# A change to a kernel

A Trainium2 kernel in Tile. Each change is traced through the code before it is run; then its result is given, and at the end why.

## The inputs

From the reference program:

~~~python
D_MODEL = 2048
BATCH = 1
SEQ = 512
DEPTH = 1
CHUNK = 64
Q_BLOCK = 128
N_MIXERS = 3
RMS_EPS = 1e-6
SB_HEADS = 16
SB_HEAD_DIM = D_MODEL // SB_HEADS
HG_HEADS = 16
HG_KEY_DIM = D_MODEL // HG_HEADS
HG_VAL_DIM = D_MODEL // HG_HEADS
HG_WIDTH = HG_HEADS * HG_KEY_DIM
MLA_HEADS = 16
MLA_NOPE = 128
MLA_ROPE = 64
MLA_V = 128
MLA_Q_RANK = 768
MLA_KV_RANK = 512
ROPE_THETA = 10000.0
D_FF = 4 * D_MODEL
kernel_name = "hybrid_stickbreak_hgrn2_mla_stream"
_drawn_inputs = setup_inputs
def setup_inputs(seed: int = 0) -> dict:
    key = jax.random.key(seed)
    ks = jax.random.split(key, 20)
    n_sb, n_hg, n_mla = _n_layers_of(0), _n_layers_of(1), _n_layers_of(2)
    def w(k, shape, fan_in):
        return jax.random.normal(k, shape, jnp.float32) * (fan_in ** -0.5)
    def gain(k, shape):
        return 1.0 + 0.02 * jax.random.normal(k, shape, jnp.float32)
    return {
        "x": jax.random.normal(ks[0], (BATCH, SEQ, D_MODEL), jnp.float32),
        "positions": jnp.broadcast_to(jnp.arange(SEQ, dtype=jnp.int32), (BATCH, SEQ)),
        "norm_mix": gain(ks[1], (DEPTH, D_MODEL)),
        "norm_mlp": gain(ks[2], (DEPTH, D_MODEL)),
        "final_norm": gain(ks[3], (D_MODEL,)),
        "sb_w_qkv": w(ks[4], (n_sb, D_MODEL, 3 * SB_HEADS * SB_HEAD_DIM), D_MODEL),
        "sb_w_o": w(ks[5], (n_sb, SB_HEADS * SB_HEAD_DIM, D_MODEL), SB_HEADS * SB_HEAD_DIM),
        "hg_w_in": w(ks[6], (n_hg, D_MODEL, 3 * HG_WIDTH + HG_HEADS * HG_VAL_DIM), D_MODEL),
        "hg_lb_logits": 0.5 * jax.random.normal(ks[7], (DEPTH, HG_WIDTH), jnp.float32),
        "hg_g_norm": gain(ks[8], (n_hg, HG_VAL_DIM)),
        "hg_w_o": w(ks[9], (n_hg, HG_HEADS * HG_VAL_DIM, D_MODEL), HG_HEADS * HG_VAL_DIM),
        "mla_w_dkv": w(ks[10], (n_mla, D_MODEL, MLA_Q_RANK + MLA_KV_RANK + MLA_ROPE), D_MODEL),
        "mla_q_norm": gain(ks[11], (n_mla, MLA_Q_RANK)),
        "mla_kv_norm": gain(ks[12], (n_mla, MLA_KV_RANK)),
        "mla_w_uq": w(ks[13], (n_mla, MLA_Q_RANK, MLA_HEADS * (MLA_NOPE + MLA_ROPE)), MLA_Q_RANK),
        "mla_w_ukv": w(ks[14], (n_mla, MLA_KV_RANK, MLA_HEADS * (MLA_NOPE + MLA_V)), MLA_KV_RANK),
        "mla_w_o": w(ks[15], (n_mla, MLA_HEADS * MLA_V, D_MODEL), MLA_HEADS * MLA_V),
        "mlp_w1": w(ks[16], (DEPTH, D_MODEL, D_FF), D_MODEL),
        "mlp_w2": w(ks[17], (DEPTH, D_FF, D_MODEL), D_FF),
    }
def setup_inputs(seed=0):
    import zlib
    import numpy as np
    out = dict(_drawn_inputs(seed))
    spreads = {}
    factors = {'norm_mix': 3.896, 'norm_mlp': 3.344, 'final_norm': 2.939}
    for name, (base, spread) in spreads.items():
        noise = np.random.default_rng([zlib.crc32(name.encode()), seed]).standard_normal(out[name].shape)
        drawn = base * np.exp(spread * noise) if base else spread * noise
        out[name] = __import__('jax').numpy.asarray(drawn.astype(out[name].dtype))
    for name, factor in factors.items():
        out[name] = (out[name] * factor).astype(out[name].dtype)
    return out
~~~

## The kernel

This version passes the check below.

~~~python
from contextlib import ExitStack
import concourse.bass as bass
import concourse.tile as tile
from concourse import mybir
from concourse._compat import with_exitstack
from concourse.masks import make_identity
F32 = mybir.dt.float32
F32R = mybir.dt.float32r
AF = mybir.ActivationFunctionType
ALU = mybir.AluOpType
PSUM = bass.MemoryType.PSUM
DRAM = bass.MemoryType.DRAM
P = 128
S = 512
D = 2048
DF = 8192
H = 16
NT = S // P
NK = D // P
W = 512
G = 2
EPS = 1e-6
NWARM = 10
class Panel:
    def __init__(self, srcs, nk, acts, weights_still, evac):
        self.srcs = srcs
        self.nk = nk
        self.acts = acts
        self.weights_still = weights_still
        self.evac = evac
@with_exitstack
def trunk_kernel(
    ctx: ExitStack,
    tc: tile.TileContext,
    x: bass.AP,
    x_t: bass.AP,
    g_mix: bass.AP,
    g_mlp: bass.AP,
    g_fin: bass.AP,
    w_qkv: bass.AP,
    w_o: bass.AP,
    w_1: bass.AP,
    w_2: bass.AP,
    out: bass.AP,
):
    nc = tc.nc
    const = ctx.enter_context(tc.tile_pool(name="const", bufs=1))
    tp = ctx.enter_context(tc.tile_pool(name="tp", bufs=60))
    wp = ctx.enter_context(tc.tile_pool(name="wp", bufs=6))
    rp = ctx.enter_context(tc.tile_pool(name="rp", bufs=2))
    acc_a = ctx.enter_context(tc.tile_pool(name="acc_a", bufs=4, space=PSUM))
    dram = ctx.enter_context(tc.tile_pool(name="dram", bufs=1, space=DRAM))
    h_dram = {(tb, n): dram.tile([P, W], F32, name=f"h_{tb}_{n}") for tb in range(NT) for n in range(4)}
    a_dram = {(name, u, i): dram.tile([P, 2, 256], F32, name=f"a{name}_{u}_{i}")
              for name in ("11", "12", "s1", "s4", "s2", "s3", "22") for u in range(DF // 512) for i in range(2)}
    homes = {"more": tp}
    def slot(dt=F32, name="t", pool=None):
        return (pool or tp).tile([P, W], dt, name=name, tag="t")
    def f(ap):
        return ap.bitcast(F32)
    gm = const.tile([P, NK], F32, name="gm")
    gl = const.tile([P, NK], F32, name="gl")
    nc.gpsimd.dma_start(gm, g_mix)
    ones = const.tile([P, P], F32, name="ones")
    nc.vector.memset(ones, 1.0)
    stat = const.tile([P, 64], F32, name="stat")
    nc.scalar.activation(stat[:, 0:1], ones[:, 0:1], AF.Square)
    ident = const.tile([P, P], F32, name="ident")
    make_identity(nc, ident)
    rstd = const.tile([P, NT], F32, name="rstd")
    qs, nqs = stat[:, 12:16], stat[:, 16:20]
    ss_h, ms_h, rho = stat[:, 20:36], stat[:, 36:40], stat[:, 40:44]
    cond, nrho = stat[:, 4:8], stat[:, 8:12]
    ss_f = stat[:, 44:64]
    fin = const.tile([P, 5 * NT], F32, name="fin")
    tmp = const.tile([P, 12], F32, name="tmp")
    def rsqrt(dst, v, t0, t1):
        nc.scalar.activation(t0, v, AF.Sqrt)
        nc.vector.reciprocal(t0, t0)
        nc.vector.tensor_tensor(out=t1, in0=t0, in1=t0, op=ALU.mult)
        nc.vector.tensor_tensor(out=t1, in0=t1, in1=v, op=ALU.mult)
        nc.vector.tensor_scalar(out=t1, in0=t1, scalar1=-0.5, scalar2=1.5, op0=ALU.mult, op1=ALU.add)
        nc.vector.tensor_tensor(out=dst, in0=t0, in1=t1, op=ALU.mult)
    panels, pieces = [], []
    state = {"dma": 0, "split": 0}
    raws, splits = {}, {}
    def add_panel(p):
        panels.append(p)
        p.first_piece = len(pieces)
        for g in range(p.nk // G):
            pieces.append((p, g))
    def halves(i):
        return [slice(j, j + 1) for j in range(G)] if i == 0 else [slice(0, G)]
    def load(n):
        while state["dma"] < min(n, len(pieces)):
            i = state["dma"]
            p, g = pieces[i]
            raw = rp.tile([P, G, W], F32, name="raw", tag="raw")
            at = 0
            for w, r0, c0, width in p.srcs:
                src = w[r0 + g * G * P : r0 + (g + 1) * G * P, c0 : c0 + width]
                src = src.rearrange("(j p) n -> p j n", p=P)
                for js in halves(i):
                    nc.sync.dma_start(raw[:, js, at : at + width], src[:, js, :])
                at += width
            raws[i] = raw
            state["dma"] += 1
    def split(n):
        while state["split"] < min(n, len(pieces)):
            i = state["split"]
            load(i + 1)
            raw = raws.pop(i)
            hi = wp.tile([P, G, W], F32R, name="whi", tag="w")
            lo = wp.tile([P, G, W], F32R, name="wlo", tag="w")
            for js in halves(i):
                nc.scalar.copy(hi[:, js, :], raw[:, js, :])
                nc.vector.tensor_tensor(
                    out=lo[:, js, :], in0=raw[:, js, :], in1=f(hi[:, js, :]), op=ALU.subtract)
            splits[i] = [(hi[:, j, :], lo[:, j, :]) for j in range(G)]
            state["split"] += 1
    def mm3(ps, a, b, start, stop, goes_on=False):
        nc.tensor.matmul(ps, lhsT=a[0], rhs=b[0], start=start, stop=False, skip_group_check=goes_on)
        nc.tensor.matmul(ps, lhsT=a[0], rhs=b[1], start=False, stop=False, skip_group_check=goes_on)
        nc.tensor.matmul(ps, lhsT=a[1], rhs=b[0], start=False, stop=stop, skip_group_check=goes_on)
    def ahead(i):
        split(i + 1)
        load(i + 4)
        split(i + 3)
    def run(p, pool, step=None, steps=1, behind=None):
        banks = [pool.tile([P, W], F32, name=f"acc{b}", tag="acc") for b in range(4)]
        ng = p.nk // G
        for g in range(ng):
            i = p.first_piece + g
            ahead(i)
            if behind and g == ng - 1:
                behind()
            parts = splits.pop(i)
            for b in range(4):
                if step is not None and b % (4 // steps) == 4 // steps - 1:
                    step()
                for j in range(G):
                    k = g * G + j
                    act = p.acts(k)
                    ca = slice(b * P, (b + 1) * P)
                    hi, lo = parts[j]
                    if p.weights_still:
                        a = (hi[:, ca], lo[:, ca])
                        m = act
                    else:
                        a = (act[0][:, ca], act[1][:, ca])
                        m = (hi, lo)
                    mm3(banks[b], a, m, k == 0, k == p.nk - 1)
                if g == ng - 1:
                    p.evac(b, banks[b])
    xT = {}
    o_in = [{} for _ in range(4)]
    qT, kT, vv = {}, {}, {}
    def evac_v(grp):
        def go(tb, ps):
            hi, lo = slot(F32R, "vhi"), slot(F32R, "vlo")
            nc.scalar.activation(hi, ps, AF.Copy, scale=rstd[:, tb : tb + 1])
            nc.vector.scalar_tensor_tensor(
                out=lo, in0=ps, scalar=rstd[:, tb : tb + 1], in1=f(hi), op0=ALU.mult, op1=ALU.subtract)
            vv[grp, tb] = (hi, lo)
        return go
    own = {}
    units = []
    behind = []
    def evac_qk(pair):
        def go(b, ps):
            h = 2 * pair + b % 2
            if b < 2:
                hi, lo = slot(F32R, "qhi"), slot(F32R, "qlo")
                nc.scalar.copy(hi, ps)
                nc.vector.tensor_tensor(out=lo, in0=ps, in1=f(hi), op=ALU.subtract)
                qT[h] = (hi, lo)
            else:
                t, hi, lo = slot(F32, "kt"), slot(F32R, "khi"), slot(F32R, "klo")
                nc.vector.tensor_tensor(out=t, in0=ps, in1=own["rstd_bc"], op=ALU.mult)
                nc.scalar.copy(hi, t)
                nc.vector.tensor_tensor(out=lo, in0=t, in1=f(hi), op=ALU.subtract)
                kT[h] = (hi, lo)
            if b == 3:
                units.extend((hh, qb) for hh in (2 * pair, 2 * pair + 1) for qb in range(NT))
        return go
    hn = {}
    mixes = {}
    half_in = {}
    mixed = {}
    def evac_o(c, q):
        def go(p, m, ps):
            th, nh, sign, last = SINK[p]
            tb, n = 2 * th + m, 2 * q + nh
            if (tb, n) not in hn:
                hn[tb, n] = slot(F32, "h")
                nc.scalar.copy(hn[tb, n], ps)
            else:
                t = hn[tb, n]
                nc.vector.tensor_tensor(out=t, in0=t, in1=ps, op=ALU.add if sign > 0 else ALU.subtract)
            t = hn[tb, n]
            if not last:
                return
            if c == 0:
                nc.gpsimd.dma_start(t, x[tb * P : (tb + 1) * P, n * W : (n + 1) * W], accum_op=ALU.add)
                return
            nc.sync.dma_start(h_dram[tb, n], t)
            if q == 0:
                square_h(tb, n, t)
            if m:
                if q:
                    half_ready(th, n)
                elif p == 6:
                    condition()
                    for nn in range(2):
                        for h in range(2):
                            half_ready(h, nn)
        return go
    def square_h(tb, n, t):
        junk = slot(F32, "junk")
        nc.scalar.activation(junk, t, AF.Square, accum_out=ss_h[:, tb * 4 + n : tb * 4 + n + 1])
    def square_late(tb, n):
        t = slot(F32, "h", homes["more"])
        nc.sync.dma_start(t, h_dram[tb, n])
        nc.scalar.activation(t, t, AF.Square, accum_out=ss_h[:, tb * 4 + n : tb * 4 + n + 1])
    def half_ready(th, n):
        pairs = (2 * n, 2 * n + 1)
        side.append(lambda: scale_h(th, n))
        for kp in pairs:
            side.append(lambda kp=kp: turn_h(th, kp))
        if th == 0:
            for kp in pairs:
                if kp < 4:
                    mixes[kp] = mix_h(kp)
                side.append(mixes[kp % 4][kp // 4])
        elif n < 2:
            side.extend(mixes[kp][5] for kp in pairs)
        else:
            rest = [[mixes[kp - 4][i] for kp in pairs] for i in (2, 3, 4, 6)]
            if n == 3:
                owed[:] = rest
            else:
                ends = [theirs + mine for mine, theirs in zip(rest, owed)]
                side.extend(t for tasks in ends for t in tasks)
    owed = []
    def scaled_split(ps, g, k):
        hi, lo = slot(F32R, "thi"), slot(F32R, "tlo")
        nc.scalar.activation(hi, ps, AF.Copy, scale=g[:, k : k + 1])
        nc.vector.scalar_tensor_tensor(
            out=lo, in0=ps, scalar=g[:, k : k + 1], in1=f(hi), op0=ALU.mult, op1=ALU.subtract)
        return hi, lo
    def condition():
        v = tmp[:, 0:4]
        by_n = ss_h.rearrange("p (b n) -> p b n", n=4)
        nc.vector.tensor_tensor(out=v, in0=by_n[:, :, 0], in1=by_n[:, :, 1], op=ALU.add)
        nc.vector.tensor_scalar(out=v, in0=v, scalar1=2.0 / D, scalar2=EPS, op0=ALU.mult, op1=ALU.add)
        nc.scalar.activation(v, v, AF.Sqrt)
        nc.vector.reciprocal(cond, v)
    def token_scales():
        sums, t0 = tmp[:, 8:12], tmp[:, 4:8]
        nc.vector.tensor_reduce(
            out=sums, in_=ss_h.rearrange("p (b n) -> p b n", n=4), axis=mybir.AxisListType.X, op=ALU.add)
        nc.vector.tensor_scalar(out=ms_h, in0=sums, scalar1=1.0 / D, scalar2=EPS, op0=ALU.mult, op1=ALU.add)
        nc.vector.tensor_tensor(out=t0, in0=cond, in1=cond, op=ALU.mult)
        nc.vector.tensor_tensor(out=t0, in0=t0, in1=ms_h, op=ALU.mult)
        nc.vector.reciprocal(rho, t0)
        nc.vector.tensor_scalar(out=nrho, in0=rho, scalar1=-1.0, scalar2=None, op0=ALU.mult)
    hs = {}
    def scale_h(th, n):
        for tb in (2 * th, 2 * th + 1):
            hs[tb, n] = slot(F32, "hs")
            if n > 1 and tb % 2:
                nc.vector.tensor_scalar(
                    out=hs[tb, n], in0=hn[tb, n], scalar1=cond[:, tb : tb + 1], scalar2=None, op0=ALU.mult)
            else:
                nc.scalar.activation(hs[tb, n], hn[tb, n], AF.Copy, scale=cond[:, tb : tb + 1])
    def turn_h(th, kp):
        n, jj = kp // 2, kp % 2
        tag = "at" if jj else "ot"
        if th == 0:
            tag = "z"
        ps = att_ps.tile([P, 2, 256], F32, name="ht", tag=tag, bufs=2 if tag == "z" else 1)
        for i in range(2):
            c = slice((2 * jj + i) * P, (2 * jj + i + 1) * P)
            for m in range(2):
                nc.tensor.transpose(out=ps[:, i, m * P : (m + 1) * P], in_=hs[2 * th + m, n][:, c], identity=ident)
        t = slot(F32, "hin").rearrange("p (i q) -> p i q", q=256)
        for i in range(2):
            nc.scalar.activation(t[:, i, :], ps[:, i, :], AF.Copy, scale=gl[:, 2 * kp + i : 2 * kp + i + 1])
        half_in[th, kp] = t
    def operand(name):
        pool = homes["more"] if name in ("22h", "22l") else tp
        return slot(F32R, name, pool).rearrange("p (i q) -> p i q", q=256)
    def mix_tasks(blocks, keep):
        got = {}
        def part(name, a):
            hi, lo = operand(name + "h"), operand(name + "l")
            nc.scalar.copy(hi, a)
            nc.vector.tensor_tensor(out=lo, in0=a, in1=f(hi), op=ALU.subtract)
            keep(name, hi, lo)
        def mix(name, a, b, op, over=None):
            got[name] = over if over is not None else slot(F32, "mix").rearrange("p (i q) -> p i q", q=256)
            nc.vector.tensor_tensor(out=got[name], in0=a, in1=b, op=op)
        def s1():
            mix("s1", blocks(1, 0), blocks(1, 1), ALU.subtract)
            part("s1", got["s1"])
        def s4():
            mix("s2", got["s1"], blocks(0, 0), ALU.subtract, got["s1"])
            mix("s4", blocks(0, 1), got["s2"], ALU.add, blocks(0, 1))
            part("s4", got["s4"])
        def s3():
            mix("s3", blocks(0, 0), blocks(1, 0), ALU.subtract)
            part("s3", got["s3"])
        return [lambda: part("11", blocks(0, 0)), lambda: part("12", blocks(0, 1)), s1, s4,
                lambda: part("s2", got["s2"]), s3, lambda: part("22", blocks(1, 1))]
    def mix_h(jp):
        def keep(name, hi, lo):
            mixed.setdefault(name, {})[jp] = (hi, lo)
        return mix_tasks(lambda th, kh: half_in[th, jp + 4 * kh], keep)
    def mix_a(u, done):
        def keep(name, *parts):
            for i, t in enumerate(parts):
                nc.sync.dma_start(a_dram[name, u, i], f(t))
        return mix_tasks(lambda th, kh: done[th, kh], keep)
    def mix_o(g):
        def keep(name, hi, lo):
            mixed.setdefault(name, {})["o", g] = (hi, lo)
        return mix_tasks(lambda th, kh: o_in[g][th, kh], keep)
    def load_a(c, names):
        for name in names:
            for pl in range(2):
                parts = (operand(name + "h"), operand(name + "l"))
                for i, t in enumerate(parts):
                    nc.sync.dma_start(f(t), a_dram[name, 2 * c + pl, i])
                mixed[name][c, pl] = parts
    ORDER = (
        ("11", "a", "x", (0, 1)),
        ("12", "c", "z", None),
        ("s1", "a", "y", "b"),
        ("s4", "b", "y", (0, 1)),
        ("s2", "a", "x", "c"),
        ("s3", "b", "x", None),
        ("22", "a", "x", None),
    )
    FIRST = {"a": (0, 0), "b": (1, 1), "c": (1, 0)}
    class Unit:
        def __init__(self, block, jn, width, evac):
            self.block, self.jn, self.width, self.evac = block, jn, width, evac
            self.raw, self.acc = {}, {}
        def fetch(self, chain):
            for pc in range(2):
                pool, tag = {"a": (homes["r"], "ra"), "b": (homes["r"], "rb"), "c": (rp, "raw")}[chain]
                t = pool.tile([P, self.jn, self.width], F32, name=tag, tag=tag,
                              bufs={"a": 4, "b": 2, "c": 2}[chain])
                nc.sync.dma_start(t, self.block(*FIRST[chain], pc))
                self.raw[chain, pc] = t
    units2 = []
    order = []
    ready = {}
    done = {"split": 0, "run": 0}
    def split2(upto):
        while done["split"] < min(upto, len(order)):
            i = done["split"]
            n, p = order[i]
            u, (_, chain, _, more) = units2[n], ORDER[p]
            parts = []
            for pc in range(2):
                raw = u.raw[chain, pc]
                hi = wp.tile([P, u.jn, u.width], F32R, name="whi", tag="w")
                lo = wp.tile([P, u.jn, u.width], F32R, name="wlo", tag="w")
                nc.scalar.copy(hi, raw)
                nc.vector.tensor_tensor(out=lo, in0=raw, in1=f(hi), op=ALU.subtract)
                parts.append((hi, lo))
                if more == "c" and n <= NO:
                    nc.gpsimd.dma_start(raw, u.block(*FIRST["c"], pc), accum_op=ALU.add)
                elif more == "b" and n == NO:
                    nc.gpsimd.dma_start(raw, u.block(*FIRST["b"], pc), accum_op=ALU.add)
                elif more in ("b", "c"):
                    nc.vector.tensor_tensor(out=raw, in0=raw, in1=u.raw[more, pc], op=ALU.add)
                elif more:
                    nc.gpsimd.dma_start(raw, u.block(*more, pc), accum_op=ALU.add)
            ready[i] = parts
            done["split"] += 1
            for number, chain, ahead_by in ((1 if n == NO else 4, "c", 1), (5, "b", 1), (6, "a", 2)):
                if p == number and n + ahead_by < len(units2):
                    units2[n + ahead_by].fetch(chain)
    side = []
    def run2(count, pools, pace=1, step=None):
        for _ in range(count):
            i = done["run"]
            done["run"] += 1
            un, p = order[i]
            u, still = units2[un], NO <= un < END1
            n = 256 if still else W
            left, _, name, _ = ORDER[p]
            split2(i + 2)
            parts = ready.pop(i)
            fresh = (name, 0) not in u.acc
            for s in range(2):
                if fresh:
                    u.acc[name, s] = pools[name].tile([P, W], F32, name="acc2", tag="acc")
                ps = u.acc[name, s][:, 0:n]
                cs = slice(s * P, (s + 1) * P)
                for j in range(2 * u.jn):
                    hi, lo = (t[:, j % u.jn, :] for t in parts[j // u.jn])
                    ah, al = (t[:, j % 2, :] for t in mixed[left][u.key(j)])
                    start, stop = fresh and j == 0, j == 2 * u.jn - 1
                    if still:
                        mm3(ps, (hi[:, cs], lo[:, cs]), (ah, al), start, stop, True)
                    else:
                        mm3(ps, (ah[:, cs], al[:, cs]), (hi, lo), start, stop, True)
                u.evac(p, s, ps)
                if step:
                    step()
                for _ in range(pace):
                    if side:
                        go = side.pop(0)
                        if go:
                            go()
            if (un, p) in afterwards:
                afterwards[un, p]()
    afterwards = {}
    def evac_1(u):
        got, done = {}, {}
        tasks = mix_a(u, done)
        def tile_of(name):
            if name not in got:
                pool = homes["more"] if name == "y1" else tp
                got[name] = slot(F32, name, pool).rearrange("p (i q) -> p i q", q=256)
            return got[name]
        def store(t, th, kh):
            nc.scalar.activation(t, t, AF.Square)
            done[th, kh] = t
            if (th, kh) == (1, 0):
                side.extend([tasks[2], None, tasks[3], None, None, tasks[4], None, tasks[5], None])
            else:
                side.append(tasks[{(0, 0): 0, (0, 1): 1, (1, 1): 6}[th, kh]])
        def go(p, s, ps):
            if p == 0:
                nc.scalar.copy(tile_of("p1")[:, s, :], ps)
            elif p == 1:
                c = tile_of("p1")
                nc.vector.tensor_tensor(out=c[:, s, :], in0=ps, in1=c[:, s, :], op=ALU.add)
                if s:
                    nc.scalar.activation(c, c, AF.Relu)
                    store(c, 0, 0)
            elif p == 2:
                nc.scalar.copy(tile_of("y1")[:, s, :], ps)
            elif p == 3:
                got["y", s] = ps
            elif p == 4:
                c = tile_of("u2")
                nc.scalar.copy(c[:, s, :], ps)
                nc.vector.tensor_tensor(out=c[:, s, :], in0=got["y", s], in1=c[:, s, :], op=ALU.subtract)
                if s:
                    nc.scalar.activation(c, c, AF.Relu)
                    store(c, 0, 1)
            elif p == 5:
                c = tile_of("y1")
                nc.vector.tensor_tensor(out=c[:, s, :], in0=c[:, s, :], in1=ps, op=ALU.subtract)
                if s:
                    nc.scalar.activation(c, c, AF.Relu)
                    store(c, 1, 1)
            elif p == 6:
                c = tile_of("c21")
                nc.scalar.activation(c[:, s, :], ps, AF.Relu)
                if s:
                    store(c, 1, 0)
        return go
    SINK = ((0, 0, 1, False), (0, 0, 1, True), (1, 1, 1, False), (0, 1, 1, False), (0, 1, -1, True), (1, 1, -1, True),
            (1, 0, 1, True))
    def evac_2(c, q):
        def go(p, m, ps):
            th, nh, sign, last = SINK[p]
            tb, n = 2 * th + m, 2 * q + nh
            t = hn[tb, n]
            by = (rho if sign > 0 else nrho)[:, tb : tb + 1]
            nc.vector.scalar_tensor_tensor(out=t, in0=ps, scalar=by, in1=t, op0=ALU.mult, op1=ALU.add)
            if last and c == NC2 - 1:
                final(tb, n)
        return go
    def final(tb, n):
        t = hn[tb, n]
        ends = 3 if tb < 2 else 2
        at = tb * 5 + (4 if n == ends else n)
        junk = slot(F32, "junk")
        nc.scalar.activation(junk, t, AF.Square, accum_out=ss_f[:, at : at + 1])
        if n != ends:
            nc.gpsimd.tensor_tensor(out=t, in0=t, in1=g_bc[n], op=ALU.mult)
        if n == 5 - ends:
            base = fin[:, tb : tb + 1]
            nc.vector.tensor_reduce(
                out=base, in_=ss_f[:, tb * 5 : tb * 5 + 4], axis=mybir.AxisListType.X, op=ALU.add)
            nc.vector.tensor_scalar(out=base, in0=base, scalar1=1.0 / D, scalar2=EPS, op0=ALU.mult, op1=ALU.add)
        if n == ends:
            finish(tb)
    g_bc = {}
    def load_h(ns):
        for n in ns:
            for tb in range(NT):
                hn[tb, n] = slot(F32, "h")
                nc.sync.dma_start(hn[tb, n], h_dram[tb, n])
    def load_gain():
        for n in range(4):
            g_bc[n] = slot(F32, "gain")
            nc.scalar.dma_start(g_bc[n], g_fin[:, n * W : (n + 1) * W].broadcast_to([P, W]))
            nc.gpsimd.tensor_scalar(out=g_bc[n], in0=g_bc[n], scalar1=-0.5, scalar2=None, op0=ALU.mult)
        nc.vector.memset(ss_f, 0.0)
    def first_weights():
        units2[0].fetch("c")
        split2(1)
    def finish(tb):
        ends = 3 if tb < 2 else 2
        base, v, t0, t1, r = (fin[:, 4 * i + tb : 4 * i + tb + 1] for i in range(5))
        last = ss_f[:, tb * 5 + 4 : tb * 5 + 5]
        nc.scalar.activation(t0, last, AF.Sqrt, scale=1.0 / D, bias=base)
        nc.vector.tensor_scalar(out=v, in0=last, scalar1=1.0 / D, scalar2=base, op0=ALU.mult, op1=ALU.add)
        nc.vector.reciprocal(t0, t0)
        nc.vector.scalar_tensor_tensor(out=t1, in0=t0, scalar=v, in1=t0, op0=ALU.mult, op1=ALU.mult)
        nc.vector.scalar_tensor_tensor(out=r, in0=t1, scalar=-3.0, in1=t0, op0=ALU.add, op1=ALU.mult)
        for n in (ends, 0, 5 - ends, 1):
            y = hn[tb, n]
            if n == ends:
                nc.vector.scalar_tensor_tensor(out=y, in0=y, scalar=r, in1=g_bc[n], op0=ALU.mult, op1=ALU.mult)
            elif n < 2:
                nc.scalar.activation(y, y, AF.Copy, scale=r)
            else:
                nc.vector.tensor_scalar(out=y, in0=y, scalar1=r, scalar2=None, op0=ALU.mult)
            queue = nc.scalar if n < 2 else nc.sync
            queue.dma_start(out[tb * P : (tb + 1) * P, n * W : (n + 1) * W], y)
    x_acts = xT.__getitem__
    qkv_panels = []
    for grp in range(4):
        p = Panel([(w_qkv, 0, 2 * D + grp * W, W)], NK, x_acts, False, evac_v(grp))
        add_panel(p)
        qkv_panels.append(p)
        for pair in (2 * grp, 2 * grp + 1):
            p = Panel([(w_qkv, 0, pair * 256, 256), (w_qkv, 0, D + pair * 256, 256)], NK, x_acts, True, evac_qk(pair))
            add_panel(p)
            qkv_panels.append(p)
    N1 = DF // 512
    NC2 = DF // 1024
    def unit_1(u):
        def block(kh, nh, pc):
            r, c = kh * 1024 + pc * 512, u * 512 + nh * 256
            return w_1[r : r + 512, c : c + 256].rearrange("(j p) n -> p j n", p=P)
        x = Unit(block, 4, 256, evac_1(u))
        x.key = lambda j: j // 2
        return x
    def unit_2(w, c, q, evac, key):
        def block(kh, nh, pc):
            r, cc = 512 * (2 * c + pc) + 256 * kh, 1024 * q + 512 * nh
            return w[r : r + 256, cc : cc + 512].rearrange("(j p) n -> p j n", p=P)
        x = Unit(block, 2, W, evac(c, q))
        x.key = lambda j: key(c, j // 2)
        return x
    NO = 4
    END1 = NO + N1
    units2.extend(unit_2(w_o, c, q, evac_o, lambda c, j: ("o", 2 * c + j)) for c in range(2) for q in range(2))
    units2.extend(unit_1(u) for u in range(N1))
    units2.extend(unit_2(w_2, c, q, evac_2, lambda c, j: (c, j)) for c in range(NC2) for q in range(2))
    order.append((0, 0))
    for un in range(len(units2)):
        if un == NO:
            order.extend([(NO + 1, 0), (NO, 1), (NO + 1, 1)])
        order.extend((un, p) for p in range(1, 5) if (un, p) not in order)
        if un + 1 < len(units2) and un != NO:
            order.append((un + 1, 0))
        order.extend((un, p) for p in range(5, 7))
    attention = ExitStack()
    apool = attention.enter_context(tc.tile_pool(name="ap", bufs=2, side="right"))
    own["first"] = apool.tile([P, S], F32, name="first", tag="first", bufs=1)
    nc.gpsimd.memset(own["first"], 0.0)
    nc.gpsimd.tensor_copy(own["first"][:, 0:P], ident)
    own["rstd_bc"] = apool.tile([P, S], F32, name="rstd_bc", tag="rstd_bc", bufs=1)
    with tc.tile_pool(name="att_ps", bufs=1, space=PSUM) as att_ps:
        with tc.tile_pool(name="xp", bufs=3) as xp:
            sq = xp.tile([P, G, S], F32, name="sq", tag="sq", bufs=1)
            warm = att_ps.tile([P, W], F32, name="warm", tag="z", bufs=2)
            for _ in range(NWARM):
                nc.tensor.matmul(warm[:, 0:P], lhsT=ones, rhs=ones, start=True, stop=True)
            def square(c, xc):
                if c == 0:
                    nc.scalar.activation(sq, xc, AF.Square)
                else:
                    x2 = xp.tile([P, G, S], F32, name="x2", tag="x2", bufs=1)
                    nc.scalar.activation(x2, xc, AF.Square)
                    nc.vector.tensor_tensor(out=sq, in0=sq, in1=x2, op=ALU.add)
            for c in range(NK // G):
                xc = xp.tile([P, G, S], F32, name="xc", tag="xc")
                rows = x_t[c * G * P : (c + 1) * G * P, :].rearrange("(j p) t -> p j t", p=P)
                if c == 0:
                    for j in range(G):
                        nc.sync.dma_start(xc[:, j, :], rows[:, j, :])
                        if j == 0:
                            load(1)
                else:
                    nc.sync.dma_start(xc, rows)
                for j in range(G):
                    xT[c * G + j] = scaled_split(xc[:, j, :], gm, c * G + j)
                if c < 2:
                    split(c + 1)
                square(c, xc)
            nc.vector.tensor_tensor(out=sq[:, 0, :], in0=sq[:, 0, :], in1=sq[:, 1, :], op=ALU.add)
            def stats():
                ps = att_ps.tile([P, W], F32, name="bc", tag="z", bufs=2)
                nc.tensor.matmul(ps, lhsT=ones, rhs=sq[:, 0, :], start=True, stop=True)
                v, t0, t1 = (xp.tile([P, S], F32, name=n, tag="xq") for n in ("v", "t0", "t1"))
                nc.vector.tensor_scalar(out=v, in0=ps, scalar1=1.0 / D, scalar2=EPS, op0=ALU.mult, op1=ALU.add)
                rstd_bc = own["rstd_bc"]
                rsqrt(rstd_bc, v, t0, t1)
                for tb in range(NT):
                    c = slice(tb * P, (tb + 1) * P)
                    nc.vector.tensor_tensor(out=t0[:, c], in0=rstd_bc[:, c], in1=ident, op=ALU.mult)
                nc.vector.tensor_reduce(
                    out=rstd, in_=t0.rearrange("p (b q) -> p b q", q=P), axis=mybir.AxisListType.X, op=ALU.add)
                nc.vector.tensor_scalar(out=qs, in0=rstd, scalar1=float(P) ** -0.5, scalar2=None, op0=ALU.mult)
                nc.vector.tensor_scalar(out=nqs, in0=qs, scalar1=-1.0, scalar2=None, op0=ALU.mult)
            later = [None] * 4 + [stats]
            def once():
                if later:
                    go = later.pop(0)
                    if go:
                        go()
            nc.sync.dma_start(gl, g_mlp)
            run(qkv_panels[0], acc_a, once)
        homes["r"] = ctx.enter_context(tc.tile_pool(name="ra", bufs=4))
        with attention:
            at_hi, at_lo = {}, {}
            def scores(u):
                h, qb = u
                n = S - qb * P
                q, k = qT[h], kT[h]
                z = att_ps.tile([P, W], F32, name="z", tag="z", bufs=2)
                qc, kc = slice(qb * P, (qb + 1) * P), slice(qb * P, S)
                mm3(z[:, 0:n], (q[0][:, qc], q[1][:, qc]), (k[0][:, kc], k[1][:, kc]), True, True)
                rest = apool.tile([P, S + 1], F32, name="rest", tag="rest")
                beta = apool.tile([P, S], F32, name="beta", tag="beta")
                nc.gpsimd.memset(rest[:, 0:1], 0.0)
                nc.scalar.activation(rest[:, 1 : n + 1], z[:, 0:n], AF.Sigmoid, scale=nqs[:, qb : qb + 1])
                nc.scalar.activation(beta[:, 0:n], z[:, 0:n], AF.Sigmoid, scale=qs[:, qb : qb + 1])
                nc.vector.tensor_tensor_scan(
                    out=rest[:, 1 : n + 1], data0=rest[:, 1 : n + 1], data1=own["first"][:, 0:n],
                    initial=0.0, op0=ALU.mult, op1=ALU.max)
                nc.vector.tensor_tensor(out=beta[:, 0:n], in0=beta[:, 0:n], in1=rest[:, 0:n], op=ALU.mult)
                return u, beta
            def turn(u, beta):
                h, qb = u
                n = S - qb * P
                ps = att_ps.tile([P, W], F32, name="at", tag="at")
                for kb in range(NT - qb):
                    nc.tensor.transpose(
                        out=ps[:, kb * P : (kb + 1) * P], in_=beta[:, kb * P : (kb + 1) * P], identity=ident)
                if qb == 0:
                    at_hi[h] = apool.tile([P, 13, P], F32R, name="athi", tag="athi", bufs=1)
                    at_lo[h] = apool.tile([P, 13, P], F32R, name="atlo", tag="atlo", bufs=1)
                d = slice(4 * qb, 3 * qb + 4)
                nc.scalar.copy(at_hi[h][:, d, :], ps[:, 0:n].rearrange("p (b q) -> p b q", q=P))
                nc.vector.tensor_tensor(
                    out=at_lo[h][:, d, :], in0=ps[:, 0:n].rearrange("p (b q) -> p b q", q=P),
                    in1=f(at_hi[h][:, d, :]), op=ALU.subtract)
                if qb == NT - 1:
                    weighed.append(h)
            def values(h):
                ps = att_ps.tile([P, W], F32, name="ot", tag="ot")
                hc = slice((h % 4) * P, (h % 4 + 1) * P)
                for kb in range(NT - 1, -1, -1):
                    v = vv[h // 4, kb]
                    blocks = slice(kb, 4 * kb + 1, 3)
                    mm3(ps[:, 0 : (kb + 1) * P], (v[0][:, hc], v[1][:, hc]),
                        (at_hi[h][:, blocks, :], at_lo[h][:, blocks, :]), kb == NT - 1, kb == 0)
                g, kh, i = h // 4, h % 4 // 2, h % 2
                for th in range(2):
                    if i == 0:
                        o_in[g][th, kh] = slot(F32, "oin").rearrange("p (i q) -> p i q", q=256)
                    nc.scalar.copy(o_in[g][th, kh][:, i, :], ps[:, th * 256 : (th + 1) * 256])
                if h % 4 == 3:
                    tasks = mix_o(g)
                    if g % 2 == 0:
                        owed_o[:] = tasks
                    else:
                        side.extend(t for both in zip(owed_o, tasks) for t in both)
            weighed, owed_o = [], []
            def step():
                if weighed:
                    values(weighed.pop(0))
                if len(behind) == 2 or (behind and not units):
                    turn(*behind.pop(0))
                if units:
                    behind.append(scores(units.pop(0)))
            for p in qkv_panels[1:-1]:
                run(p, acc_a, step, 2)
            units2[0].fetch("a")
            units2[0].fetch("b")
            units2[1].fetch("a")
            def step_on():
                step()
                if side:
                    side.pop(0)()
            run(qkv_panels[-1], acc_a, step_on, 2, behind=first_weights)
            one = {"x": acc_a, "y": acc_a, "z": acc_a}
            run2(8, one, 0, step)
            while units or behind or weighed:
                step()
        homes["more"] = ctx.enter_context(tc.tile_pool(name="more", bufs=12, side="right"))
        run2(order.index((NO - 1, 1)) - done["run"], one, 1)
        run2(1, one, 2)
        run2(order.index((NO + 1, 0)) + 1 - done["run"], one, 3)
    with tc.tile_pool(name="acc_b", bufs=4, space=PSUM) as acc_b:
        pools = {"x": acc_a, "y": acc_b, "z": acc_b}
        def begin(names, ns):
            def go():
                load_h(ns)
                load_a(0, names)
            return go
        last = END1 - 1
        for p, names, ns in ((0, ("11",), ()), (1, ("12",), (0,)), (2, ("s1",), (1,)), (3, ("s4", "s2"), ()),
                             (4, ("s3", "22"), ()), (5, (), (2,)), (6, (), (3,))):
            afterwards[last, p] = begin(names, ns)
        for c in range(1, NC2):
            def queue_loads(c=c):
                for name, *_ in ORDER:
                    side.extend([lambda name=name: load_a(c, (name,)), None])
            afterwards[END1 + 2 * (c - 1), 5] = queue_loads
        afterwards[END1 + 2 * NC2 - 3, 5] = load_gain
        for i in range(2 * NT):
            afterwards[NO + 4 + i, 1] = lambda i=i: square_late(i // 2, 2 + i % 2)
        afterwards[NO + 4 + 2 * NT, 1] = token_scales
        run2(6, pools, pace=2)
        run2(len(order) - done["run"], pools)
def kernel(x, norm_mix, norm_mlp, final_norm, sb_w_qkv, sb_w_o, mlp_w1, mlp_w2, **unused):
    import numpy as np
    import concourse.bacc as bacc
    from concourse.bass_utils import run_bass_kernel_spmd
    def columns(g):
        return np.ascontiguousarray(np.asarray(g).reshape(NK, P).T)
    arrays = {
        "x": np.ascontiguousarray(np.asarray(x)[0, ::-1, :]),
        "x_t": np.ascontiguousarray(np.asarray(x)[0, ::-1, :].T),
        "g_mix": columns(norm_mix),
        "g_mlp": columns(norm_mlp),
        "g_fin": np.ascontiguousarray(np.asarray(final_norm).reshape(1, D)),
        "w_qkv": np.ascontiguousarray(np.asarray(sb_w_qkv)[0]),
        "w_o": np.ascontiguousarray(np.asarray(sb_w_o)[0]),
        "w_1": np.ascontiguousarray(np.asarray(mlp_w1)[0]),
        "w_2": np.ascontiguousarray(np.asarray(mlp_w2)[0]),
    }
    nc = bacc.Bacc("TRN2", target_bir_lowering=False, num_devices=1)
    args = [
        nc.dram_tensor(name + "_dram", a.shape, mybir.dt.from_np(a.dtype), kind="ExternalInput").ap()
        for name, a in arrays.items()
    ]
    y = nc.dram_tensor("y_dram", (S, D), F32, kind="ExternalOutput").ap()
    with tile.TileContext(nc) as tc:
        trunk_kernel(tc, *args, y)
    r = run_bass_kernel_spmd(nc, [{name + "_dram": a for name, a in arrays.items()}], core_ids=[0])
    got = r.results[0]["y_dram"]
    return np.ascontiguousarray(got[::-1, :])[None]
~~~

## The check

Each version is built for the chip and then run in the instruction-level simulator with its race detector on. The run must end, and the outputs must be finite and agree with the reference within bounds. A version can fail by a data race, a semaphore race, a deadlock, NaN or inf, wrong values, a read of memory that it has not written, or a refusal by the build. The simulator fills memory that was never written with NaN and refuses most reads of bytes that still belong to an earlier tile. Tile gives a tile its slot at its first write; tiles of one tag take their slots in the order in which the code first writes them, while other ready work may be reordered; a deadlock over slots is found when the kernel is built. The race detector takes semaphore waits and drains, with what follows from them, as order. Queue order serves between TensorE's matmuls and transposes, except in the row-tile case below; on another engine it does not order a compute instruction's write after an earlier compute instruction's read, whatever the distance. It also counts as data races, when nothing orders them, two engines on one PSUM bank and 32-partition quadrant, reads included; two matmuls from different row tiles of one tiling mode into one bank and quadrant; and two Pool instructions in which different Q7 cores both read or both write the same 16 partitions, the cores being counted from each operand's start partition. A wait on an engine's compute instruction covers its earlier compute instructions. Most reads of SBUF or PSUM bytes last written under another tensor's name are refused, padding included.

## Change 1, to the kernel above

~~~diff
--- before.py
+++ after.py
@@ -20,7 +20,7 @@
 W = 512
 G = 2
 EPS = 1e-6
-NWARM = 10
+NWARM = 14
 class Panel:
     def __init__(self, srcs, nk, acts, weights_still, evac):
         self.srcs = srcs
@@ -45,8 +45,8 @@
 ):
     nc = tc.nc
     const = ctx.enter_context(tc.tile_pool(name="const", bufs=1))
-    tp = ctx.enter_context(tc.tile_pool(name="tp", bufs=60))
-    wp = ctx.enter_context(tc.tile_pool(name="wp", bufs=6))
+    tp = ctx.enter_context(tc.tile_pool(name="tp", bufs=56))
+    wp = ctx.enter_context(tc.tile_pool(name="wp", bufs=8))
     rp = ctx.enter_context(tc.tile_pool(name="rp", bufs=2))
     acc_a = ctx.enter_context(tc.tile_pool(name="acc_a", bufs=4, space=PSUM))
     dram = ctx.enter_context(tc.tile_pool(name="dram", bufs=1, space=DRAM))
@@ -60,7 +60,7 @@
         return ap.bitcast(F32)
     gm = const.tile([P, NK], F32, name="gm")
     gl = const.tile([P, NK], F32, name="gl")
-    nc.gpsimd.dma_start(gm, g_mix)
+    nc.scalar.dma_start(gm, g_mix)
     ones = const.tile([P, P], F32, name="ones")
     nc.vector.memset(ones, 1.0)
     stat = const.tile([P, 64], F32, name="stat")
@@ -113,7 +113,10 @@
             hi = wp.tile([P, G, W], F32R, name="whi", tag="w")
             lo = wp.tile([P, G, W], F32R, name="wlo", tag="w")
             for js in halves(i):
-                nc.scalar.copy(hi[:, js, :], raw[:, js, :])
+                if i:
+                    nc.scalar.copy(hi[:, js, :], raw[:, js, :])
+                else:
+                    nc.vector.tensor_copy(out=hi[:, js, :], in_=raw[:, js, :])
                 nc.vector.tensor_tensor(
                     out=lo[:, js, :], in0=raw[:, js, :], in1=f(hi[:, js, :]), op=ALU.subtract)
             splits[i] = [(hi[:, j, :], lo[:, j, :]) for j in range(G)]
@@ -384,6 +387,23 @@
                 if p == number and n + ahead_by < len(units2):
                     units2[n + ahead_by].fetch(chain)
     side = []
+    def multiply(u, still, left, parts, s, ps, fresh):
+        cs = slice(s * P, (s + 1) * P)
+        for j in range(2 * u.jn):
+            hi, lo = (t[:, j % u.jn, :] for t in parts[j // u.jn])
+            ah, al = (t[:, j % 2, :] for t in mixed[left][u.key(j)])
+            start, stop = fresh and j == 0, j == 2 * u.jn - 1
+            if still:
+                mm3(ps, (hi[:, cs], lo[:, cs]), (ah, al), start, stop, True)
+            else:
+                mm3(ps, (ah[:, cs], al[:, cs]), (hi, lo), start, stop, True)
+    def last_two(u, *parts):
+        for s in range(2):
+            for p in (5, 6):
+                left, _, name, _ = ORDER[p]
+                ps = u.acc[name, s]
+                multiply(u, False, left, parts[p - 5], s, ps, False)
+                u.evac(p, s, ps)
     def run2(count, pools, pace=1, step=None):
         for _ in range(count):
             i = done["run"]
@@ -394,20 +414,16 @@
             left, _, name, _ = ORDER[p]
             split2(i + 2)
             parts = ready.pop(i)
+            if un == len(units2) - 1 and p == 5:
+                last_two(u, parts, ready.pop(i + 1))
+                done["run"] += 1
+                return
             fresh = (name, 0) not in u.acc
             for s in range(2):
                 if fresh:
                     u.acc[name, s] = pools[name].tile([P, W], F32, name="acc2", tag="acc")
                 ps = u.acc[name, s][:, 0:n]
-                cs = slice(s * P, (s + 1) * P)
-                for j in range(2 * u.jn):
-                    hi, lo = (t[:, j % u.jn, :] for t in parts[j // u.jn])
-                    ah, al = (t[:, j % 2, :] for t in mixed[left][u.key(j)])
-                    start, stop = fresh and j == 0, j == 2 * u.jn - 1
-                    if still:
-                        mm3(ps, (hi[:, cs], lo[:, cs]), (ah, al), start, stop, True)
-                    else:
-                        mm3(ps, (ah[:, cs], al[:, cs]), (hi, lo), start, stop, True)
+                multiply(u, still, left, parts, s, ps, fresh)
                 u.evac(p, s, ps)
                 if step:
                     step()
~~~

### Trace

1. The diff, in order.
   - `NWARM` 10 to 14: four more warm-up matmuls into the `warm` tile (att_ps, tag `z`).
   - `tp` 60 to 56 slots of [128, 512] 4-byte elements; `wp` 6 to 8 slots of 4096 bytes.
   - `gm` load moves from the gpsimd queue to the scalar queue.
   - In `split`, piece 0's `hi` is written by `nc.vector.tensor_copy` instead of `nc.scalar.copy`.
   - The matmul loop moves into `multiply`; `last_two` interleaves steps 5 and 6 of the last unit over banks `u.acc["x", s]`.
   - `run2` branches to `last_two`, adds one to `done["run"]` and returns.

2. SBUF space. `tp` loses 4 × 2048 = 8192 bytes per partition; `wp` gains 2 × 4096 = 8192. The sum is unchanged, so allocation fits as before.

3. Warm-up. The added matmuls use `start=True` into `warm[:, 0:P]`, same engine, same bank, result unread. `ones` is written by the memset first. Nothing comes of it.

4. `gm`. It is a plain copy without cast or accumulate, which the Trainium skill's DMA page permits on the ACT queue. Its first reader is `scaled_split`, which depends on it by tile.

5. Piece 0. `halves(0)` gives two slices of [128, 1, 512]. `tensor_copy` from F32 SBUF to F32R SBUF on VectorE, then the subtract reads the same slice. Tile adds the same-engine wait for this read after write. The reading `lo = raw - hi` remains exact whatever rounding `hi` gets.

6. `tp`: can 56 slots carry the qkv phase? Long-lived tiles: `xT` has NK = 16 entries of two tiles, 32 in all, read by every panel through panel 11. Each `vv[grp]` is 4 × 2 = 8, last read by `values(4*grp+3)`. Each pair holds q: 2 × 2 and k: 2 × 2, 8 in all, plus a transient `kt` that `klo`'s own writer reads. `o_in` gains two tiles per pair, at even h.

7. Panels run v0, p0, p1, v1, p2, p3, v2, p4, p5, v3, p6, p7 (0 to 11). With `steps` = 2, each panel makes 16 steps, enough to score 8 units, turn them and form the two heads' values.
   - Panel 0: 32 + 8 = 40.
   - Panel 1: +8 = 48.
   - Panel 2: pair 0 leaves (-8), `o_in` +2, pair 1 +8: 50.
   - Panel 3: -8 +2, v0 leaves -8: 36; v1 +8: 44.
   - Panel 4: 52.
   - Panel 5: -8 +2 = 46; then +8 = 54. At the last `klo`: 46 + 6 + 3 = 55, which fits 56.
   - Panel 6: -8 +2 -8 = 40, being 32 `xT` + 8 `o_in`; v2 makes 48.

8. Are the 8 `o_in` tiles of groups 0 and 1 freed by then? Their readers are the `mix_o` tasks. `values(7)` puts them on `side`, but `for p in qkv_panels[1:-1]: run(p, acc_a, step, 2)` uses `step`, which never pops `side`; only `step_on` in the last panel and `run2` do. They stay live. Those tasks also take `slot` tiles of this tag through `operand`, so they cannot move ahead of earlier first writes.

9. Panel 7 (pair 4). Before the last k: 48 + 4 + 2 = 54; then kt 55, khi 56, klo 57. That is over 56 by program-order count. Is it stuck? The scheduler may run other ready work: `kt` has already read bank 3, so panel 8's matmuls can start, and `scores((8, 0..3))` need only qT[8] and kT[8], both written. Turns of head 8 need `at`, `athi`, `atlo`, free after head 7. After `scores((8, 3))` four tiles are released and klo of head 9 gets a slot. A program-order count alone is therefore too strict; this place closes.

10. The same rule applied to the passing 60: panel 10 begins its evacuation at 32 + 12 + 8 = 52, and its last klo asks for 52 + 6 + 3 = 61. Head 12's scores can free four early, and panel 11's first matmuls can free `xT` tiles. The constant 60 is thus consistent with passing.

11. Panel 8 (pair 5) at 56. Steps 1 to 8 score heads 8 and 9; step 7 calls `values(8)`, which takes `o_in[2][0,0]` and `o_in[2][1,0]`. By the last g all pair 4 q/k tiles are gone: 32 `xT` + 10 `o_in` + 8 `vv[2]` = 50.
    - b = 0: qhi, qlo of head 10: 52.
    - b = 1: head 11: 54.
    - b = 2: kt 55, khi 56, klo of head 10: the 57th.

12. What could be freed without klo of head 10?
    - kt: its last reader is `nc.vector.tensor_tensor(out=lo, in0=t, in1=f(hi), op=ALU.subtract)`, the very write that needs the slot.
    - q10 and khi10: read by `scores((10, ...))`, which also reads klo10 as `k[1]`.
    - q11: needs head 11's k, allocated later.
    - `vv[2]`: last read by `values(11)`, after head 11's scores.
    - `o_in` (10): mix tasks allocate later tiles of the same tag, per step 8.
    - `xT` (32): last read in panel 11. Panel 9 needs bank 3 of `acc_a` (4 buffers), whose reader in panel 8 is head 11's `kt` write, itself a later first write of tag `t`. Panels 10 and 11 are further behind.
    Pair 4 is already finished, so the escape of step 9 is absent. All 56 slots are held and each holder waits on the 57th: a cycle on every schedule. With 60 slots this panel peaks at 50 + 6 + 3 = 59 and passes.

13. `wp` at 8 slots only relaxes the `w` tag; `split2(i + 2)` keeps at most two entries of four tiles ready, which fits.

14. `last_two`. At p = 5, `split2(i + 2)` has split i and i + 1, so `ready.pop(i + 1)` exists. Both steps accumulate into `x` with `start` false; per s, step 5 is evacuated before step 6 adds, the same sequence as before for each bank. VectorE's read and the next matmul on that bank are ordered by Tile. `evac_2` reaches n = 3 then n = 2 for tb 2 and 3; `base` is formed at n == 3, before `finish` at n == 2. `done["run"]` ends two higher, and no `afterwards` key names the last unit. Values stand.

15. Weighing: the regrouping, the queue move and the vector copy all hold. The slot cut leaves the `t` tag one short at klo of head 10 in panel 8, regardless of reordering. The forecast is a deadlock over slots, found while the kernel is built.

Verdict before the run: it deadlocks (chance of passing: 4 in 100).

### Result

The version deadlocked.

~~~text
DeadlockException: Deadlock detected!
Tile rb_5332 (needed by I-5333, InstDMACopy from kernel.py::357) is waiting for a slot of tag 'rb' (without tag= or offset=, a tile's tag is its name) of pool 'ra' (bufs=2); all of that tag's slots are held by rb_4460, rb_4462.
Tile ra_5389 (needed by I-5390, InstDMACopy from kernel.py::357) is waiting for a slot of tag 'ra' (without tag= or offset=, a tile's tag is its name) of pool 'ra' (bufs=4); all of that tag's slots are held by ra_4456, ra_4458, ra_4464, ra_4466.
Tile rest_3834 (needed by I-3836, InstMemset from kernel.py::654) is waiting for a slot of tag 'rest' (without tag= or offset=, a tile's tag is its name) of pool 'ap' (bufs=2); all of that tag's slots are held by rest_3773, rest_3796.
Tile klo_3737 (needed by I-3740, InstTensorTensor from kernel.py::184) is waiting for a slot of tag 't' of pool 'tp' (bufs=56); all of that tag's slots are held by khi_3736, kt_3735, oin_1249, oin_1251, oin_1682, oin_1684, oin_2389, oin_2391, oin_2822, oin_2824, oin_3529, oin_3531, qhi_3715, qhi_3725, qlo_3716, qlo_3726, thi_362, thi_366, thi_379, thi_383, thi_398, thi_402, thi_411, thi_415, thi_424, thi_428, thi_437, thi_441, thi_450, thi_454, thi_463, thi_467, tlo_363, tlo_367, tlo_380, tlo_384, tlo_399, tlo_403, tlo_412, tlo_416, tlo_425, tlo_429, tlo_438, tlo_442, tlo_451, tlo_455, tlo_464 [cut]
Tile whi_3878 (needed by I-3880, InstTensorCopy from kernel.py::117) is waiting for a slot of tag 'w' of pool 'wp' (bufs=8); all of that tag's slots are held by whi_3675, whi_3705, whi_3759, whi_3811, wlo_3676, wlo_3706, wlo_3760, wlo_3812.
Tile raw_3937 (needed by I-3938, InstDMACopy from kernel.py::104) is waiting for a slot of tag 'raw' (without tag= or offset=, a tile's tag is its name) of pool 'rp' (bufs=2); all of that tag's slots are held by raw_3809, raw_3876.
[cut]
~~~

## Why change 1 failed

Another version passed the same check. Against the failing version (the hunks that bear on the fault; 2 others are left out):

~~~diff
--- before.py
+++ after.py
@@ -45,8 +45,8 @@
 ):
     nc = tc.nc
     const = ctx.enter_context(tc.tile_pool(name="const", bufs=1))
-    tp = ctx.enter_context(tc.tile_pool(name="tp", bufs=56))
-    wp = ctx.enter_context(tc.tile_pool(name="wp", bufs=8))
+    tp = ctx.enter_context(tc.tile_pool(name="tp", bufs=60))
+    wp = ctx.enter_context(tc.tile_pool(name="wp", bufs=6))
     rp = ctx.enter_context(tc.tile_pool(name="rp", bufs=2))
     acc_a = ctx.enter_context(tc.tile_pool(name="acc_a", bufs=4, space=PSUM))
     dram = ctx.enter_context(tc.tile_pool(name="dram", bufs=1, space=DRAM))
@@ -368,8 +368,12 @@
             parts = []
             for pc in range(2):
                 raw = u.raw[chain, pc]
-                hi = wp.tile([P, u.jn, u.width], F32R, name="whi", tag="w")
-                lo = wp.tile([P, u.jn, u.width], F32R, name="wlo", tag="w")
+                if i == len(order) - 1:
+                    hi = homes["r"].tile([P, u.jn, u.width], F32R, name="whi", tag="ra", bufs=4)
+                    lo = rp.tile([P, u.jn, u.width], F32R, name="wlo", tag="raw", bufs=2)
+                else:
+                    hi = wp.tile([P, u.jn, u.width], F32R, name="whi", tag="w")
+                    lo = wp.tile([P, u.jn, u.width], F32R, name="wlo", tag="w")
                 nc.scalar.copy(hi, raw)
                 nc.vector.tensor_tensor(out=lo, in0=raw, in1=f(hi), op=ALU.subtract)
                 parts.append((hi, lo))
~~~

The pool cut to `tp` `bufs=56` causes it; the build stops at `klo_3737` of tag `t`. Pools hand out a slot at first write, so once all slots are held, the next first write of `t` waits for a holder's last reader.

At the evacuation of bank 2 in `qkv_panels[8]` (pair 5) the live tiles are:
- `xT`: 32
- `o_in` of heads 0 to 9: 10
- `vv[2]`: 8
- q of heads 10 and 11: 4
- `kt` and `khi`: 2

That is 56, so `klo` is the 57th. The printed holders agree: ten `oin`, two `qhi`, two `qlo`, `kt_3735`, `khi_3736`, and `thi`/`tlo`; the list is cut before any `vhi`/`vlo`.

No holder can leave. `kt` and `khi` are read by the write that waits. The q tiles and `vv[2]` wait for head 10 or 11. The `mix_o` tasks, the readers of the `o_in` tiles, come later in the code and first write later tiles of tag `t` themselves, so they cannot move ahead of `klo`. `xT` lasts until panel 11, and panel 9 needs the bank that head 11's `kt` must read. The `rest`, `w`, `raw`, `ra` and `rb` waits likely follow from this.

Hunk 1 restores 60 slots, and this panel peaks at 50 + 6 + 3 = 59: a cure. It also returns `wp` to 6, while `last_two` holds two entries of four tiles; hunk 2 therefore places the last entry in `ra` and `raw`. The rule comes from the stated behaviour of Tile, and the message confirms it.

On a chip. The build stops while the instructions are being ordered, so no program exists and nothing reaches a chip.

The trace in hindsight. Steps 11 and 12 decided it, with the right cause: 32 + 10 + 8 = 50, then four q tiles, `kt` and `khi` make 56, and the 57th is `klo` of head 10, which the message names as `klo_3737`.

Step 9's doubt is settled: panel 7 also counts to 57, yet ordering went past it, since `scores` of head 8 can free four tiles. Step 10's 61 against 60 is likewise settled by the passing versions. Step 13's two entries of four tiles fit `bufs=8`; whether six slots would serve `last_two` without hunk 2 is not run. Steps 3 to 5 and 14 found nothing in the warm-up, the queue move, the vector copy or `last_two`; the printed hunks of the passing version leave these lines alone, and two hunks are not shown.

To carry over. When a change lowers `bufs` of a tag shared by long-lived tiles, count the live tiles at each phase's peak, and at the first write beyond the limit check whether any holder's last reader can run without that write: panel 7 could, panel 8 could not.
